# A change to a kernel

A Trainium2 kernel in raw Bass. Each change is traced through the code before it is run; then its result is given, and at the end why.

## The inputs

From the reference program:

~~~python
D_MODEL = 1024
BATCH = 1
SEQ = 256
DEPTH = 2
GRID_W = 64
CTX_LEN = 256
NA_HEADS = 8
NA_HEAD_DIM = 64
NA_WIN_ROWS = 8
NA_WIN_COLS = 16
NA_RPB_ROWS = 2 * NA_WIN_ROWS - 1
NA_RPB_COLS = 2 * NA_WIN_COLS - 1
GQA_HEADS = 8
GQA_KV_HEADS = 2
GQA_HEAD_DIM = 64
Q_BLOCK = 128
ROPE_THETA = 10000.0
HY_WIDTH = 512
HY_SHORT = 3
HY_FILTER_BANDS = 8
HY_FILTER_EMB = 1 + 2 * HY_FILTER_BANDS
HY_FILTER_HIDDEN = 64
HY_FAST_DECAY = 0.3
HY_SLOW_DECAY = 1.5
HY_DECAY_TARGET = 1e-2
PEER_HEADS = 8
PEER_NKEYS = 128
PEER_EXPERTS = PEER_NKEYS * PEER_NKEYS
PEER_DKEY = 256
PEER_TOPK = 16
PEER_CHUNK = 128
N_BRANCHES = 3
NA_WIDTH = NA_HEADS * NA_HEAD_DIM
GQA_Q_WIDTH = GQA_HEADS * GQA_HEAD_DIM
GQA_KV_WIDTH = GQA_KV_HEADS * GQA_HEAD_DIM
IN_SPLITS = (NA_WIDTH, NA_WIDTH, NA_WIDTH, GQA_Q_WIDTH, GQA_KV_WIDTH, GQA_KV_WIDTH, 3 * HY_WIDTH, N_BRANCHES * D_MODEL)
IN_COLS = sum(IN_SPLITS)
ALPHA = (2 * DEPTH) ** 0.25
BETA = (8 * DEPTH) ** -0.25
LN_EPS = 1e-5
RMS_EPS = 1e-6
~~~

The reference program's inputs, by name, type and shape:

~~~text
x: float32 [1, 256, 1024]
c: float32 [1, 1024]
ctx: float32 [1, 256, 1024]
c_ctx: float32 [1024]
w_ada: float32 [2, 1024, 6144]
b_ada: float32 [2, 6144]
w_in: float32 [2, 1024, 6912]
na_rpb: float32 [2, 8, 15, 31]
gqa_q_gain: float32 [2, 64]
gqa_k_gain: float32 [2, 64]
hy_short_w: float32 [2, 3, 1536]
hy_short_b: float32 [2, 1536]
hy_f_w1: float32 [2, 17, 64]
hy_f_b1: float32 [2, 64]
hy_f_freq1: float32 [2, 64]
hy_f_w2: float32 [2, 64, 64]
hy_f_b2: float32 [2, 64]
hy_f_freq2: float32 [2, 64]
hy_f_w3: float32 [2, 64, 1024]
hy_f_b3: float32 [2, 1024]
hy_bias: float32 [2, 512]
w_br_a: float32 [2, 512, 1024]
w_br_b: float32 [2, 512, 1024]
w_br_c: float32 [2, 512, 1024]
w_out: float32 [2, 1024, 1024]
ln1_g: float32 [2, 1024]
ln1_b: float32 [2, 1024]
peer_w_q: float32 [2, 1024, 2048]
peer_sub_keys: float32 [2, 2, 128, 128]
peer_u: float32 [2, 16384, 1024]
peer_v: float32 [2, 16384, 1024]
ln2_g: float32 [2, 1024]
ln2_b: float32 [2, 1024]
~~~

## The kernel

This version passes the check below. Parts that the changes do not touch are left out, as marked.

~~~python
import math
from contextlib import ExitStack
import numpy as np
import concourse.bass as bass
from concourse import mybir
f32 = mybir.dt.float32
u32 = mybir.dt.uint32
ALU = mybir.AluOpType
ACT = mybir.ActivationFunctionType
AX = mybir.AxisListType
P = 128
D = 1024
KT = D // P
DEPTH = 2
TX = 256
NT = 2 * TX // P
GRID_W = 64
ROWS = TX // GRID_W
HEADS, DH = 8, 64
KVH = 2
HY = 512
CT = HY // P
FREQ_TILES = 4
EMB, HID = 17, 64
RPB_R, RPB_C = 15, 31
PEER_H, NKEYS, TOPK = 8, 128, 16
HP = 2 * PEER_H
SLOTS = PEER_H * TOPK
EXPERTS = NKEYS * NKEYS
IN_COLS = 6912
ALPHA = (2 * DEPTH) ** 0.25
LN_EPS, RMS_EPS = 1e-5, 1e-6
SCALE = DH ** -0.5
BC = 512
MASKED = -1.0e30
LOWEST = -3.0e38
TWO_PI = 2.0 * math.pi
PI_A = 6.28125
PI_B = float(np.float32(np.round((TWO_PI - PI_A) * 2 ** 22) / 2 ** 22))
PI_C = TWO_PI - PI_A - PI_B
ROUNDER = 1.5 * 2.0 ** 23
PI_IN = 3.1415925
NB = 8
QA, KA, VA_, QB, KVB, X0, X1, XV, GATES = 0, 512, 1024, 1536, 2048, 2304, 2816, 3328, 3840
class Steps:
    def __init__(self, eng, sem):
        self.eng, self.sem, self.n = eng, sem, 0
    def __call__(self, ins):
        self.n += 1
        ins.then_inc(self.sem, 1)
        self.eng.wait_ge(self.sem, self.n)
def program(nc, a, scratch, out):
    ctx = ExitStack()
    with ctx:
        def sb(name, shape, dt=f32):
            return ctx.enter_context(nc.sbuf_tensor(name, shape, dt))
        def sem(name):
            return ctx.enter_context(nc.semaphore(name))
        arena = sb("arena", [P, 200 * 256])
        def at(kib, *dims, dt=None):
            n = int(np.prod(dims))
            o = int(kib * 256)
            assert o + n <= 200 * 256
            v = arena[:, o:o + n]
            if dt is not None:
                v = v.bitcast(dt)
            if len(dims) > 1:
                names = "abcde"[:len(dims)]
                v = v.rearrange(f"p ({' '.join(names)}) -> p {' '.join(names)}", **dict(zip(names, dims)))
            return v
        ps = ctx.enter_context(nc.psum_tensor("ps", [P, 8, 512], f32))
# ... lines 72 to 81 left out
        S = dict(nc=nc, a=a, scratch=scratch, out=out, sb=sb, sem=sem, at=at, ps=ps, x=x, ident=ident,
# ... lines 83 to 87 left out
            def _(pool):
                pool.memset(ident[:], 0.0).then_inc(setup_done, 1)
                pool.memset(ones[:], 1.0).then_inc(setup_done, 1)
                pool.memset(eps_ln[:], LN_EPS).then_inc(setup_done, 1)
                pool.memset(ones_but_first[:], 1.0).then_inc(setup_done, 1)
                pool.wait_ge(setup_done, 4)
                pool.memset(ones_but_first[0:1, :], 0.0).then_inc(setup_done, 1)
                pool.affine_select(out=ident[:], in_=ident[:], compare_op=ALU.not_equal, fill=1.0, base=0,
                                   pattern=[[-1, P]], channel_multiplier=1).then_inc(setup_done, 1)
                pool.wait_ge(setup_done, 6)
            @block.sync
            def _(sp):
                sp.dma_start(x[:, 0:2, :], a["x"][0].rearrange("(t p) d -> p t d", p=P)).then_inc(consts_loaded, 16)
                sp.dma_start(x[:, 2:4, :], a["ctx"][0].rearrange("(t p) d -> p t d", p=P)).then_inc(consts_loaded, 16)
                sp.dma_start(rope_cos[:], a["k_cos"]).then_inc(consts_loaded, 16)
                sp.dma_start(rope_sin[:], a["k_sin"]).then_inc(consts_loaded, 16)
                sp.dma_start(iota16[:], a["k_iota"]).then_inc(consts_loaded, 16)
                sp.wait_ge(consts_loaded, 80)
        for l in range(DEPTH):
            for stage in (modulation_and_filter, mixer, peer):
                own, sems = ExitStack(), []
                def stage_sem(name):
                    sems.append(nc.alloc_semaphore(name=name))
                    return sems[-1]
                with own:
                    stage(l, {**S, "sem": stage_sem, "own": own})
# ... lines 114 to 116 left out
def modulation_and_filter(l, S):
    nc, a, at, ps = S["nc"], S["a"], S["at"], S["ps"]
    def sem(name):
        return S["sem"](f"{name}_f{l}")
    NBLK = 6 * D // BC
    ring = at(32, 2, KT, BC)
    ksp = at(64, 6, HY)
    F = at(76, 4, 6, P)
    G = at(88, FREQ_TILES, TX)
# ... lines 126 to 151 left out
    SPECTRA = (0, 1, 3, 4, 5)
    N_LOADS = 14
    with nc.Block() as block:
        @block.sync
        def _(sp):
            for b in range(NBLK):
                if b >= 2:
                    sp.wait_ge(block_used, b - 1)
                sp.dma_start(ring[:, b % 2], a["w_ada"][l].rearrange("(p t) n -> p t n", t=KT)[:, :, b * BC:(b + 1) * BC]
                             ).then_inc(block_in[b % 2], 16)
            sp.wait_ge(ada_added, NBLK)
            sp.dma_start(S["scratch"]["mod"][l], brow[0:2, :]).then_inc(mod_stored, 16)
            sp.wait_ge(mod_stored, 16)
        @block.gpsimd
        def _(pool):
            pool.memset(hid[HID:HID + 1, 5, :], 1.0).then_inc(ones_row, 1)
            col = lambda name: a[name][l].rearrange("(h o) -> h o", o=1)
            for dst, src in ((cin[:, 0, :], a["c"][0].rearrange("(p t) -> p t", t=KT)),
                             (cin[:, 1, :], a["c_ctx"].rearrange("(p t) -> p t", t=KT)),
                             (zT[0:EMB, :], a["k_z"]), (w1[0:EMB, :], a["hy_f_w1"][l]), (w2[0:HID, :], a["hy_f_w2"][l]),
                             (vecs[0:HID, 0:1], col("hy_f_b1")), (vecs[0:HID, 1:2], col("hy_f_freq1")),
                             (vecs[0:HID, 2:3], col("hy_f_b2")), (vecs[0:HID, 3:4], col("hy_f_freq2")),
                             (w3[0:HID, :], a["hy_f_w3"][l]), (w3[HID:HID + 1, :], a["hy_f_b3"][l:l + 1, :]),
                             (dec, a["k_decay"]), (F, a["k_fwd"]),
                             (brow[0:2, :], a["b_ada"][l].partition_broadcast(2))):
                pool.dma_start(dst, src).then_inc(loaded, 16)
        @block.scalar
        def _(act):
            act.dma_start(G, a["k_inv"]).then_inc(inverse_in, 16)
            act.wait_ge(loaded, 16 * N_LOADS)
            act.activation(csig, cin, ACT.Sigmoid).then_inc(sig_ready, 1)
            for i in range(2):
                act.wait_ge(arg_ready, i + 1)
                act.activation(hid[0:HID, 4 + i], hid[0:HID, 0], ACT.Sin).then_inc(sin_ready, 1)
            for i in range(4):
                act.wait_ge(k_ready, i + 1)
                if i:
                    act.wait_ge(abs_used, i)
                act.activation(kabs, kk[:, i], ACT.Abs).then_inc(abs_ready, 1)
            act.wait_ge(inverse_in, 16)
        @block.vector
        def _(dve):
            step = Steps(dve, dve_step)
            dve.wait_ge(sig_ready, 1)
            dve.tensor_tensor(csilu, cin, csig, ALU.mult).then_inc(silu_ready, 1)
            arg, turns = hid[0:HID, 0], hid[0:HID, 1]
            def add_bias(b):
                part = b * BC // D
                dve.wait_ge(ada_ready, b + 1)
                dve.scalar_tensor_tensor(out=brow[0:2, b * BC:(b + 1) * BC], in0=ps[0:2, b % 2, :],
                                         scalar=1.0 if part in (1, 4) else 0.0, in1=brow[0:2, b * BC:(b + 1) * BC],
                                         op0=ALU.add, op1=ALU.add).then_inc(ada_added, 1)
            dve.wait_ge(loaded, 16 * N_LOADS)
            for i in range(2):
                dve.wait_ge(hidden_ps, i + 1)
                if i:
                    dve.wait_ge(sin_ready, i)
                step(dve.tensor_scalar(arg, ps[0:HID, 7, 0:TX], vecs[0:HID, 2 * i:2 * i + 1],
                                       vecs[0:HID, 2 * i + 1:2 * i + 2], ALU.add, ALU.mult))
                step(dve.tensor_scalar(turns, arg, 1.0 / TWO_PI, ROUNDER, ALU.mult, ALU.add))
                step(dve.tensor_scalar(turns, turns, ROUNDER, None, ALU.subtract))
                for part in (PI_A, PI_B, PI_C):
                    step(dve.scalar_tensor_tensor(out=arg, in0=turns, scalar=-part, in1=arg, op0=ALU.mult, op1=ALU.add))
                dve.tensor_scalar(arg, arg, PI_IN, -PI_IN, ALU.min, ALU.max).then_inc(arg_ready, 1)
                add_bias(i)
            for i in range(4):
                dve.wait_ge(k_ps, i + 1)
                dve.tensor_tensor(kk[:, i], ps[:, 2 + i, :], dec[:, i // 2], ALU.mult).then_inc(k_ready, 1)
            add_bias(2)
            dve.wait_ge(norm_ready, 1)
            step(dve.reciprocal(rnorm, ps[:, 6, :]))
            for n, m in enumerate(SPECTRA):
                dve.wait_ge(spec_ps, n + 1)
                dve.tensor_tensor(ksp[:, m], ps[:, 2 + n % 4, :], rnorm, ALU.mult).then_inc(spec_ready, 1)
            for b in range(3, NBLK):
                add_bias(b)
        @block.tensor
        def _(pe):
            def ada(b):
                pe.wait_ge(block_in[b % 2], 16 * (b // 2 + 1))
                if b >= 2:
                    pe.wait_ge(ada_added, b - 1)
                for k in range(KT):
                    last = pe.matmul(ps[0:2, b % 2, :], csilu[:, :, k], ring[:, b % 2, k, :],
                                     start=(k == 0), stop=(k == KT - 1))
                last.then_inc(ada_ready, 1)
                pe.wait_ge(ada_ready, b + 1)
                pe.sem_inc(block_used, 1)
            pe.wait_ge(loaded, 16 * N_LOADS)
            pe.matmul(ps[0:HID, 7, 0:TX], w1[0:EMB, :], zT[0:EMB, :], start=True, stop=True).then_inc(hidden_ps, 1)
            pe.wait_ge(silu_ready, 1)
            ada(0)
            pe.wait_ge(sin_ready, 1)
            pe.matmul(ps[0:HID, 7, 0:TX], w2[0:HID, :], hid[0:HID, 4, :], start=True, stop=True).then_inc(hidden_ps, 1)
            ada(1)
            pe.wait_ge(sin_ready, 2)
            pe.wait_ge(ones_row, 1)
            for i in range(4):
                t, half = i // 2, i % 2
                pe.matmul(ps[:, 2 + i, :], hid[0:HID + 1, 5, t * P:(t + 1) * P], w3[0:HID + 1, half * HY:(half + 1) * HY],
                          start=True, stop=True).then_inc(k_ps, 1)
            ada(2)
            for i in range(4):
                pe.wait_ge(abs_ready, i + 1)
                w = S["ones_but_first"] if i == 1 else S["ones"]
                ins = pe.matmul(ps[:, 6, :], w[:], kabs, start=(i == 0), stop=(i == 3))
                ins.then_inc(abs_used, 1)
            pe.wait_ge(abs_used, 4)
            pe.sem_inc(norm_ready, 1)
            pe.wait_ge(k_ready, 4)
            for n, m in enumerate(SPECTRA):
                if n >= 4:
                    pe.wait_ge(spec_ready, n - 3)
                for i in range(4):
                    last = pe.matmul(ps[:, 2 + n % 4, :], F[:, i, m, :], kk[:, i], start=(i == 0), stop=(i == 3))
                last.then_inc(spec_ps, 1)
            for b in range(3, NBLK):
                ada(b)
def layer_norm_tail(dve, act_sqrt, step, r, stats, mv, sd, gain, shift, dst):
    step(dve.bn_stats(stats[:, 0, :], r[:, 0:512]))
    step(dve.bn_stats(stats[:, 1, :], r[:, 512:1024]))
    dve_ins = dve.bn_aggr(mv, stats.rearrange("p a b -> p (a b)"))
    act_sqrt(dve_ins)
    step(dve.reciprocal(sd, sd))
    step(dve.tensor_scalar(r, r, mv[:, 0:1], sd, ALU.subtract, ALU.mult))
    step(dve.tensor_tensor(r, r, gain, ALU.mult))
    return dve.tensor_tensor(dst, r, shift, ALU.add)
def mixer(l, S):
    nc, a, at, ps, x, ident = S["nc"], S["a"], S["at"], S["ps"], S["x"], S["ident"]
    def sem(name):
        return S["sem"](f"{name}_m{l}")
    need_ctx = l < DEPTH - 1
    NS = 2 if need_ctx else 1
    NQ = NS * TX
    NQT = NQ // P
# ... lines 287 to 289 left out
    F = at(76, 4, 6, P)
    G = at(88, FREQ_TILES, TX)
# ... lines 292 to 318 left out
    resid = at(76, 2, D)
    sbn = lambda n, shape: S["own"].enter_context(nc.sbuf_tensor(f"{n}_m{l}", shape, f32))
# ... lines 321 to 331 left out
    N_IN = 14
# ... lines 333 to 335 left out
    N_SMALL = 4 + 4 + 1 + 2 + 1
# ... lines 337 to 357 left out
    N_CONV = 12
    def first_of(kind):
        return next(j for j, job in enumerate(jobs) if job[0] == kind)
    units = [(br, s, h) for br in "ab" for s in range(NS) for h in range(HEADS)]
    NV = 2 * len(units)
    def gt_index(t, part):
        return 2 * t + part if t < NQT else 2 * NQT + (t - NQT)
    def keys_of(s):
        return (0, 4) if s == 0 else (2, 2)
    T_LAG, E_LAG, O_LAG = 3, 3, 5
    with nc.Block() as block:
        @block.sync
        def _(sp):
            for i, (c0, w) in enumerate(zip(blocks, widths)):
                if i >= 2:
                    sp.wait_ge(block_used, i - 1)
                src = (a["w_in"][l].rearrange("(p k) n -> p k n", k=KT) if i < N_IN else
                       a["w_out"][l].rearrange("(k p) n -> p k n", p=P))
                sp.dma_start(ring[:, i % 2, :, 0:w], src[:, :, c0:c0 + w]
                             ).then_inc(block_in[i % 2], 16)
        @block.gpsimd
        def _(pool):
            mod = S["scratch"]["mod"][l]
            for i, part in enumerate((1, 0)):
                for s in range(2):
                    pool.dma_start(modc[:, i, s, :], mod[s, part * D:(part + 1) * D].rearrange("(p k) -> p k", k=KT)
                                   ).then_inc(small_in, 16)
            for j in range(3):
                pool.dma_start(convw[:, j, :], a["hy_short_w"][l, j].rearrange("(c p) -> p c", p=P),
                               allow_slow_non_contiguous=True).then_inc(small_in, 16)
            pool.dma_start(convw[:, 3, :], a["hy_short_b"][l].rearrange("(c p) -> p c", p=P),
                           allow_slow_non_contiguous=True).then_inc(small_in, 16)
            pool.dma_start(hyb[:], a["hy_bias"][l].rearrange("(c p) -> p c", p=P),
                           allow_slow_non_contiguous=True).then_inc(small_in, 16)
            pool.dma_start(gains[:, 0, :], a["gqa_q_gain"][l].partition_broadcast(P)).then_inc(small_in, 16)
            pool.dma_start(gains[:, 1, :], a["gqa_k_gain"][l].partition_broadcast(P)).then_inc(small_in, 16)
            pool.dma_start(mask[:], a["k_mask"]).then_inc(small_in, 16)
            n = HEADS * RPB_R
            pool.memset(pad[:], 0.0).then_inc(pad_cleared, 1)
            pool.wait_ge(pad_cleared, 1)
            pool.dma_start(pad[0:n, GRID_W - 16:GRID_W - 16 + RPB_C], a["na_rpb"][l].rearrange("h r c -> (h r) c")
                           ).then_inc(rpb_step, 16)
            pool.wait_ge(rpb_step, 16)
            sc = S["scratch"]["rpb"][l]
            padv = pad[0:n, 0:1]
            shifted = bass.AP(padv.tensor, padv.offset + GRID_W - 1, [list(padv.ap[0]), [-1, GRID_W], [1, GRID_W]])
            pool.dma_start(sc, shifted).then_inc(rpb_step, 16)
            pool.wait_ge(rpb_step, 32)
            for h in range(HEADS):
                for r in range(ROWS):
                    half, row = r % 2, h * RPB_R + 7 - r
                    pool.dma_start(bias[64 * half:64 * half + 64, h, r // 2, :].rearrange("p (a b) -> p a b", a=ROWS),
                                   sc[row:row + ROWS].rearrange("a p b -> p a b")).then_inc(bias_in, 16)
            pool.wait_ge(o_ready, len(units))
            brs = [a[n][l].rearrange("(k p) n -> p k n", p=P) for n in ("w_br_a", "w_br_b", "w_br_c")]
            pool.dma_start(wbr[0], brs[0]).then_inc(br_in[0], 16)
            pool.dma_start(wbr[1], brs[1]).then_inc(br_in[1], 16)
            for s in range(NS):
                pool.dma_start(g1[:, s, :], mod[s, 2 * D:3 * D].partition_broadcast(P)).then_inc(vec_in, 16)
            pool.dma_start(ln_g, a["ln1_g"][l].partition_broadcast(P)).then_inc(vec_in, 16)
            pool.dma_start(ln_b, a["ln1_b"][l].partition_broadcast(P)).then_inc(vec_in, 16)
            pool.wait_ge(br_ps, KT)
            pool.dma_start(wbr[0], brs[2]).then_inc(br_in[0], 16)
# ... lines 421 to 502 left out
        def _(dve):
# ... lines 504 to 543 left out
            dve.scalar_tensor_tensor(out=b3, in0=b3, scalar=1.0 / SCALE,
                                     in1=mask[:].unsqueeze(1).broadcast_to([P, HEADS * 2 * ROWS, GRID_W]),
                                     op0=ALU.mult, op1=ALU.add).then_inc(bias_ready, 1)
            for t in range(NT):
                h0 = 0 if t < NQT else 8
# ... lines 549 to 551 left out
                if h0:
                    step(dve.memset(ms[:, t, 0:8], 1.0))
            dve.tensor_scalar(ms[:], ms[:], 1.0 / DH, RMS_EPS, ALU.mult, ALU.add).then_inc(ms_ready, 1)
            dve.wait_ge(root_ready, 1)
            step(dve.reciprocal(rs[:], rs[:]))
# ... lines 557 to 600 left out
            for n in range(3 * KT):
# ... lines 602 to 606 left out
                else:
                    step(dve.tensor_tensor(sg[:, n % 2, :], sg[:, n % 2, :], ps[:, 2 + n % 2, 0:NQ], ALU.mult))
                    dve.tensor_tensor(mT[:, j, :], mT[:, j, :], sg[:, n % 2, :], ALU.add).then_inc(merged, 1)
            dve.wait_ge(vec_in, 16 * (NS + 2))
            for t in range(NQT):
# ... lines 612 to 618 left out
                def root(ins):
                    ins.then_inc(var_ready, 1)
                    dve.wait_ge(sd_ready, t + 1)
# ... lines 622 to 624 left out
        def _(pe):
# ... lines 626 to 632 left out
            def arrived(i):
                pe.wait_ge(block_in[i % 2], 16 * (i // 2 + 1))
            def done_with(ins, sem_, n):
                ins.then_inc(sem_, 1)
                pe.wait_ge(sem_, n)
                pe.sem_inc(block_used, 1)
            def job(j):
# ... lines 640 to 669 left out
            def u_spectrum(s):
                pe.wait_ge(un_ready, 2 * s + 2)
                if s >= 1:
                    pe.wait_ge(yspec_ready, s)
                for m in range(FREQ_TILES):
                    for t in range(2):
                        last = pe.matmul(ps[:, 2 + m, :], F[:, 2 * t, m, :], un[:, 2 * s + t, :],
                                         start=(t == 0), stop=(t == 1))
                last.then_inc(uspec_ps, 1)
            def y_time(s):
                pe.wait_ge(yspec_ready, s + 1)
                if s == 0:
                    pe.wait_ge(un_ready, NQT)
                else:
                    pe.wait_ge(hy_done, s)
                for c in range(CT):
                    for m in range(FREQ_TILES):
                        last = pe.matmul(ps[:, 6 + c // 2, (c % 2) * TX:(c % 2 + 1) * TX], ysp[:, m, c * P:(c + 1) * P],
                                         G[:, m, :], start=(m == 0), stop=(m == FREQ_TILES - 1))
                    if c % 2:
                        last.then_inc(ytime_ps, 1)
# ... lines 691 to 714 left out
            pe.wait_ge(gt_ready, gt_index(NT - 1, 1) + 1)
            pe.wait_ge(proj_act, len(jobs))
            pe.wait_ge(hy_done, NS)
            pe.wait_ge(bias_ready, 1)
            for v in range(NV + O_LAG + 1):
                if v < NV:
# ... lines 721 to 727 left out
                    pe.matmul(ps[:, v % 4, 0:n * P], q[r0:r0 + 64, h // 2, c0:c0 + P], kk[:, k0 * P:(k0 + n) * P],
                              start=True, stop=True).then_inc(scores_ps, 1)
                w = v - T_LAG
                if 0 <= w < NV:
# ... lines 732 to 739 left out
                if 0 <= o < NV and o % 2 == 1:
# ... lines 741 to 751 left out
                    last.then_inc(o_ps, 1)
            pe.wait_ge(o_ready, len(units))
            for n in range(3 * KT):
                b, j = n // KT, n % KT
# ... lines 756 to 778 left out
            for t in range(NQT):
                if t >= 2:
                    pe.wait_ge(out_read, t - 1)
                for half in range(2):
                    for k in range(KT):
                        last = pe.matmul(ps[:, 2 * (t % 2) + half, :], mT[:, k, t * P:(t + 1) * P], ring[:, half, k, :],
                                         start=(k == 0), stop=(k == KT - 1))
                last.then_inc(out_ps, 1)
def peer(l, S):
    nc, a, at, ps, x, ident = S["nc"], S["a"], S["at"], S["ps"], S["x"], S["ident"]
    def sem(name):
        return S["sem"](f"{name}_p{l}")
    last_layer = l == DEPTH - 1
    NQT = 2 if last_layer else 4
    NS = NQT // 2
    NQ = NQT * P
    hT = at(16, KT, NT * P)
    ring = at(32, 2, KT, BC)
    diag = at(32, NB, P)
    h2 = at(64, NT, D)
    s_all = at(80, NT, HP, NKEYS)
    s_left = at(112, HP, NKEYS)
    cand = at(120, PEER_H, TOPK * TOPK)
    cand_left = at(128, PEER_H, TOPK * TOPK)
    onehot = at(136, SLOTS, TOPK)
    resid = at(144, D)
    skn = at(148, 2, P)
    skT = at(149, 2, NKEYS)
    mod2 = at(152, 2, 2, D)
    g2 = at(152, 2, D)
    ln_g, ln_b = at(160, D), at(164, D)
    rows = at(168, NB, D)
    qT = at(168, 2, 4, NT * P)
    sbn = lambda n, shape, dt=f32: S["own"].enter_context(nc.sbuf_tensor(f"{n}_p{l}", shape, dt))
    tv = sbn("tv", [P, HP, TOPK])
# ... lines 814 to 816 left out
    bp = sbn("bp", [P, PEER_H, TOPK], u32)
    part_i = at(37, 2, SLOTS, dt=u32)
    part_f = at(38, 2, SLOTS)
    chosen = at(39, 2, SLOTS)
    gsum = sbn("gsum", [P, PEER_H])
    gate = at(40, 2, PEER_H, TOPK)
    idx = sbn("idx", [P, 2, SLOTS], u32)
    idx_now = sbn("idx_now", [P, 2, NB], u32)
    act_in = sbn("act_in", [P, SLOTS])
    act_out = sbn("act_out", [P, SLOTS])
    stats, mv, sd = sbn("stats", [P, 2, 6]), sbn("mv", [P, 2]), sbn("sd", [P, 1])
    block_in = [sem(f"wq_in{i}") for i in range(2)]
    block_used = sem("wq_used")
    mod_in, vec_in = sem("mod_in"), sem("vec_in")
    h_ready, ht_ps, ht_ready = sem("h_ready"), sem("ht_ps"), sem("ht_ready")
    key_in, key_ps, key_ready = sem("key_in"), sem("key_ps"), sem("key_ready")
    q_ps, q_ready, s_ps, s_ready = sem("q_ps"), sem("q_ready"), sem("s_ps"), sem("s_ready")
    exp_in, exp_out, idx_ready = sem("exp_in"), sem("exp_out"), sem("idx_ready")
    idx_copied, slot_free = sem("idx_copied"), sem("slot_free")
    gathered = [sem(f"gathered{b}") for b in range(NB)]
    h_in_ps = sem("h_in_ps")
    u_used, v_used = sem("u_rows_used"), sem("v_rows_used")
    gelu_ready, weight_ready, diag_ready = sem("gelu_ready"), sem("weight_ready"), sem("diag_ready")
    acc_read, var_ready, sd_ready, norm_done = sem("acc_read"), sem("var_ready"), sem("sd_ready"), sem("norm_done")
    stored = sem("stored")
    dve_step = sem("dve_step")
    U, V = 0, 1
    ITERS = SLOTS // (2 * NB)
    with nc.Block() as block:
        @block.sync
        def _(sp):
            mod = S["scratch"]["mod"][l]
            for s in range(NS):
                sp.dma_start(mod2[:, 0, s, :], mod[s, 4 * D:5 * D].partition_broadcast(P)).then_inc(mod_in, 16)
                sp.dma_start(mod2[:, 1, s, :], mod[s, 3 * D:4 * D].partition_broadcast(P)).then_inc(mod_in, 16)
            sp.dma_start(skn, a["peer_sub_keys"][l].rearrange("q k d -> k q d")).then_inc(key_in, 16)
            for b in range(4):
                if b >= 2:
                    sp.wait_ge(block_used, b - 1)
                sp.dma_start(ring[:, b % 2], a["peer_w_q"][l].rearrange("(k p) n -> p k n", p=P)[:, :, b * BC:(b + 1) * BC]
                             ).then_inc(block_in[b % 2], 16)
            sp.wait_ge(h_ready, NQT)
            for s in range(NS):
                sp.dma_start(g2[:, s, :], mod[s, 5 * D:6 * D].partition_broadcast(P)).then_inc(vec_in, 16)
            sp.dma_start(ln_g, a["ln2_g"][l].partition_broadcast(P)).then_inc(vec_in, 16)
            sp.dma_start(ln_b, a["ln2_b"][l].partition_broadcast(P)).then_inc(vec_in, 16)
            if last_layer:
                for t in range(NQT):
                    sp.wait_ge(norm_done, t + 1)
                    sp.dma_start(S["out"][0, t * P:(t + 1) * P, :], x[:, t, :]).then_inc(stored, 16)
                sp.wait_ge(stored, 16 * NQT)
        @block.gpsimd
        def _(pool):
            tables = [a["peer_u"].rearrange("l e d -> (l e) d"), a["peer_v"].rearrange("l e d -> (l e) d")]
            pool.wait_ge(s_ready, 4 * NQT)
            def gather(t, kind, i, first):
                for b in range(2 * NB):
                    if b % NB == 0:
                        pool.tensor_copy(idx_now[:, b // NB, :], idx[:, t % 2, bass.ds(i * (2 * NB) + b, NB)]
                                         ).then_inc(idx_copied, 1)
                        pool.wait_ge(idx_copied, (2 * t + kind) * 2 * ITERS + i * 2 + b // NB + 1)
                    if first and b < NB:
                        if kind == V:
                            pool.wait_ge(u_used, t * SLOTS + SLOTS - NB + b + 1)
                        elif t > 0:
                            pool.wait_ge(v_used, (t - 1) * SLOTS + SLOTS - NB + b + 1)
                    else:
                        pool.wait_ge(v_used if kind == V else u_used, i * (2 * NB) + (t * SLOTS + b - NB + 1))
                        pool.sem_inc(slot_free, 1)
                    pool.indirect_dma_start(out=rows[:, b % NB, :], out_offset=None, in_=tables[kind],
                                            in_offset=bass.IndirectOffsetOnAxis(ap=idx_now[:, b // NB, b % NB:b % NB + 1], axis=0),
                                            ).then_inc(gathered[b % NB], 16)
            for t in range(NQT):
                pool.wait_ge(idx_ready, t + 1)
                for kind in (U, V):
                    gather(t, kind, 0, True)
                    with pool.Fori(1, ITERS) as i:
                        gather(t, kind, i, False)
        @block.scalar
        def _(act):
            def scores_out(act, b):
                for t in range(NQT):
                    n = b * NQT + t
                    act.wait_ge(s_ps, n + 1)
                    act.activation(s_all[:, t, 4 * b:4 * b + 4, :], ps[:, 4 + n % 4, :].rearrange("p (a b) -> p a b", b=P),
                                   ACT.Copy).then_inc(s_ready, 1)
            def take_exp(act, t):
                act.wait_ge(exp_in, t + 1)
                act.activation(gate[:, t % 2], bv[:], ACT.Exp).then_inc(exp_out, 1)
            def take_root(act, t):
                act.wait_ge(var_ready, t + 1)
                act.activation(sd[:], mv[:, 1:2], ACT.Sqrt, bias=S["eps_ln"][:]).then_inc(sd_ready, 1)
            for n in range(2 * NQT):
                t, k0 = n // 2, 4 * (n % 2)
                act.wait_ge(ht_ps, n + 1)
                act.activation(hT[:, k0:k0 + 4, t * P:(t + 1) * P], ps[:, 4 + n % 4, :].rearrange("p (a b) -> p a b", b=P),
                               ACT.Copy).then_inc(ht_ready, 1)
            act.wait_ge(key_ps, 1)
            act.activation(skT, ps[:, 0, 0:2 * P].rearrange("p (a b) -> p a b", b=P), ACT.Copy).then_inc(key_ready, 1)
            for b in range(4):
                for c in range(4):
                    n = 4 * b + c
                    act.wait_ge(q_ps, n + 1)
                    if b >= 2 and c == 0:
                        act.wait_ge(s_ps, NQT * (b - 1))
                    act.activation(qT[:, b % 2, c, 0:NQ], ps[:, 2 + n % 2, 0:NQ], ACT.Copy).then_inc(q_ready, 1)
                if b >= 1:
                    scores_out(act, b - 1)
            scores_out(act, 3)
            for t in range(NQT):
                if t == 0:
                    take_exp(act, 0)
                if t > 0:
                    act.wait_ge(u_used, t * SLOTS)
                act.activation(ps[:, 0, :], h2[:, t, 0:512], ACT.Copy)
                act.activation(ps[:, 1, :], h2[:, t, 512:1024], ACT.Copy).then_inc(h_in_ps, 1)
                act.wait_ge(u_used, (t + 1) * SLOTS)
                act.activation(act_out[:], act_in[:], ACT.Gelu).then_inc(gelu_ready, 1)
                act.wait_ge(weight_ready, t + 1)
                def diagonals(i, first):
                    for b in range(NB):
                        if not (first and t == 0):
                            act.wait_ge(v_used, i * NB + (t * SLOTS + b - NB + 1))
                        act.activation(diag[:, b, :], ident[:], ACT.Copy, scale=act_out[:, bass.ds(i * NB + b, 1)]
                                       ).then_inc(diag_ready, 1)
                diagonals(0, True)
                with act.Fori(1, SLOTS // NB) as i:
                    diagonals(i, False)
                if t + 1 < NQT:
                    take_exp(act, t + 1)
                if t > 0:
                    take_root(act, t - 1)
            take_root(act, NQT - 1)
        @block.vector
        def _(dve):
            step = Steps(dve, dve_step)
            dve.wait_ge(mod_in, 32 * NS)
            for t in range(NQT):
                step(dve.tensor_tensor(h2[:, t, :], x[:, t, :], mod2[:, 0, t // 2, :], ALU.mult))
                dve.tensor_tensor(h2[:, t, :], h2[:, t, :], mod2[:, 1, t // 2, :], ALU.add).then_inc(h_ready, 1)
            def best16(values, left, top, pos, n):
                for j in range(n):
# ... lines 959 to 970 left out
            def top_k(t):
                best16(s_all[:, t], s_left, tv[:], ti[:], HP)
                step(dve.tensor_copy(tif, ti[:]))
                pair = lambda z, p: z.rearrange("p (h q) k -> p h q k", q=2)[:, :, p, :]
                shape = [P, PEER_H, TOPK, TOPK]
                step(dve.tensor_tensor(cand.rearrange("p h (i j) -> p h i j", i=TOPK),
                                       pair(tv[:], 0).unsqueeze(3).broadcast_to(shape),
                                       pair(tv[:], 1).unsqueeze(2).broadcast_to(shape), ALU.add))
                best16(cand, cand_left, bv[:], bp[:], PEER_H)
                step(dve.tensor_copy(gsum[:], bv[:, :, 0]))
                dve.tensor_tensor(bv[:], bv[:], gsum[:].unsqueeze(2).broadcast_to([P, PEER_H, TOPK]), ALU.subtract
                                  ).then_inc(exp_in, 1)
                pos = bp[:].rearrange("p h k -> p (h k)")
                dve.tensor_scalar(part_i[:, 0, :], pos, 4, None, ALU.logical_shift_right)
                step(dve.tensor_scalar(part_i[:, 1, :], pos, 15, None, ALU.bitwise_and))
                step(dve.tensor_copy(part_f, part_i))
                for p in range(2):
                    step(dve.tensor_tensor(onehot, part_f[:, p, :].unsqueeze(2).broadcast_to([P, SLOTS, TOPK]),
                                           S["iota16"][:].unsqueeze(1).broadcast_to([P, SLOTS, TOPK]), ALU.is_equal))
                    oh = onehot.rearrange("p (h k) j -> p h k j", h=PEER_H)
                    step(dve.tensor_tensor(oh, oh, pair(tif, p).unsqueeze(2).broadcast_to(shape), ALU.mult))
                    step(dve.tensor_reduce(chosen[:, p, :], onehot, AX.X, ALU.add))
                step(dve.tensor_scalar(chosen[:, 0, :], chosen[:, 0, :], float(NKEYS), float(l * EXPERTS), ALU.mult, ALU.add))
                step(dve.tensor_tensor(chosen[:, 0, :], chosen[:, 0, :], chosen[:, 1, :], ALU.add))
                dve.tensor_copy(idx[:, t % 2, :], chosen[:, 0, :]).then_inc(idx_ready, 1)
                dve.wait_ge(exp_out, t + 1)
                step(dve.tensor_reduce(gsum[:], gate[:, t % 2], AX.X, ALU.add))
                step(dve.reciprocal(gsum[:], gsum[:]))
                step(dve.tensor_tensor(gate[:, t % 2], gate[:, t % 2],
                                       gsum[:].unsqueeze(2).broadcast_to([P, PEER_H, TOPK]), ALU.mult))
            dve.wait_ge(s_ready, 4 * NQT)
            top_k(0)
            dve.wait_ge(vec_in, 16 * (NS + 2))
            def take_sum(t):
                if t > 0:
                    dve.wait_ge(norm_done, t)
                dve.wait_ge(v_used, (t + 1) * SLOTS)
                dve.tensor_tensor(resid, ps[:, 2:4, :].rearrange("p a b -> p (a b)"), g2[:, t // 2, :], ALU.mult
                                  ).then_inc(acc_read, 1)
            def finish(t):
                dve.wait_ge(acc_read, t + 1)
                step(dve.scalar_tensor_tensor(out=resid, in0=x[:, t, :], scalar=ALPHA, in1=resid, op0=ALU.mult, op1=ALU.add))
                def root(ins):
                    ins.then_inc(var_ready, 1)
                    dve.wait_ge(sd_ready, t + 1)
                layer_norm_tail(dve, root, step, resid, stats[:], mv[:], sd[:], ln_g, ln_b, x[:, t, :]).then_inc(norm_done, 1)
            for t in range(NQT):
                dve.wait_ge(h_in_ps, t + 1)
                if t > 0:
                    take_sum(t - 1)
                    dve.wait_ge(diag_ready, t * SLOTS)
                def dot(i):
                    for b in range(NB):
                        dve.wait_ge(gathered[b], i * 16 + 16 * (t * 2 * (SLOTS // NB) + 1))
                        dve.scalar_tensor_tensor(out=rows[:, b, :], in0=rows[:, b, :], scalar=1.0,
                                                 in1=ps[:, 0:2, :].rearrange("p a b -> p (a b)"),
                                                 op0=ALU.mult, op1=ALU.mult,
                                                 accum_out=act_in[:, bass.ds(i * NB + b, 1)]).then_inc(u_used, 1)
                with dve.Fori(0, SLOTS // NB) as i:
                    dot(i)
                dve.wait_ge(gelu_ready, t + 1)
                dve.tensor_tensor(act_out[:], act_out[:], gate[:, t % 2].rearrange("p h k -> p (h k)"), ALU.mult
                                  ).then_inc(weight_ready, 1)
                if t + 1 < NQT:
                    top_k(t + 1)
                if t > 0:
                    finish(t - 1)
            take_sum(NQT - 1)
            finish(NQT - 1)
            dve.wait_ge(norm_done, NQT)
        @block.tensor
        def _(pe):
            for n in range(2 * NQT):
                t, k0 = n // 2, 4 * (n % 2)
                pe.wait_ge(h_ready, t + 1)
                if n >= 4:
                    pe.wait_ge(ht_ready, n - 3)
                for k in range(4):
                    last = pe.transpose(ps[:, 4 + n % 4, k * P:(k + 1) * P], h2[:, t, (k0 + k) * P:(k0 + k + 1) * P], ident[:])
                last.then_inc(ht_ps, 1)
            pe.wait_ge(key_in, 16)
            for q in range(2):
                last = pe.transpose(ps[:, 0, q * P:(q + 1) * P], skn[:, q, :], ident[:])
            last.then_inc(key_ps, 1)
            pe.wait_ge(ht_ready, 2 * NQT)
            pe.wait_ge(key_ready, 1)
            def scores(b):
                pe.wait_ge(q_ready, 4 * (b + 1))
                for t in range(NQT):
                    n = b * NQT + t
                    if n >= 4:
                        pe.wait_ge(s_ready, n - 3)
                    for c in range(4):
                        last = pe.matmul(ps[:, 4 + n % 4, c * P:(c + 1) * P], qT[:, b % 2, c, t * P:(t + 1) * P],
                                         skT[:, c % 2, :], start=True, stop=True)
                    last.then_inc(s_ps, 1)
            for b in range(4):
                pe.wait_ge(block_in[b % 2], 16 * (b // 2 + 1))
                for c in range(4):
                    n = 4 * b + c
                    if n >= 2:
                        pe.wait_ge(q_ready, n - 1)
                    for k in range(KT):
                        last = pe.matmul(ps[:, 2 + n % 2, 0:NQ], ring[:, b % 2, k, c * P:(c + 1) * P], hT[:, k, 0:NQ],
                                         start=(k == 0), stop=(k == KT - 1))
                    last.then_inc(q_ps, 1)
                pe.wait_ge(q_ps, 4 * (b + 1))
                pe.sem_inc(block_used, 1)
                if b >= 1:
                    scores(b - 1)
            scores(3)
            for t in range(NQT):
                if t > 0:
                    pe.wait_ge(acc_read, t)
                def add_rows(i, first, last):
                    for b in range(NB):
                        pe.wait_ge(gathered[b], i * 16 + 16 * ((2 * t + 1) * (SLOTS // NB) + 1))
                        pe.wait_ge(diag_ready, i * NB + (t * SLOTS + b + 1))
                        for n in range(2):
                            ins = pe.matmul(ps[:, 2 + n, :], diag[:, b, :], rows[:, b, n * 512:(n + 1) * 512],
                                            start=first and b == 0, stop=last and b == NB - 1)
                        ins.then_inc(v_used, 1)
                add_rows(0, True, False)
                with pe.Fori(1, SLOTS // NB - 1) as i:
                    add_rows(i, False, False)
                add_rows(SLOTS // NB - 1, False, True)
_INS = ['x', 'c', 'ctx', 'c_ctx', 'w_ada', 'b_ada', 'w_in', 'na_rpb', 'gqa_q_gain', 'gqa_k_gain', 'hy_short_w',
        'hy_short_b', 'hy_f_w1', 'hy_f_b1', 'hy_f_freq1', 'hy_f_w2', 'hy_f_b2', 'hy_f_freq2', 'hy_f_w3', 'hy_f_b3',
        'hy_bias', 'w_br_a', 'w_br_b', 'w_br_c', 'w_out', 'ln1_g', 'ln1_b', 'peer_w_q', 'peer_sub_keys', 'peer_u',
        'peer_v', 'ln2_g', 'ln2_b']
def _constants():
    f = np.float32
    L = TX
    t = np.linspace(0.0, 1.0, L, dtype=f)
    w = (f(2.0 * math.pi) * np.arange(L, dtype=f) / f(L)).astype(f)
    bands = np.linspace(1e-4, 7.0, 8, dtype=f)
    wb = (w[:, None] * bands[None]).astype(f)
    z = np.concatenate([t[:, None], np.cos(wb), -np.sin(wb)], axis=-1).astype(f)
    lo, hi = math.log(1e-2) / 1.5, math.log(1e-2) / 0.3
    deltas = np.abs(np.linspace(lo, hi, HY, dtype=f))
    decay = np.exp((-t[:, None] * deltas[None]).astype(f)).astype(f)
    N = 2 * L
    n = np.arange(L)
# ... lines 1114 to 1132 left out
    half = DH // 2
# ... lines 1134 to 1147 left out
    return {
        "k_z": ar(z.T), "k_decay": ar(decay.reshape(2, P, HY).transpose(1, 0, 2)), "k_fwd": ar(fwd), "k_inv": ar(inv),
        "k_cos": ar(cos), "k_sin": ar(sin), "k_mask": ar(np.concatenate([mask, mask])),
        "k_iota": ar(np.tile(np.arange(TOPK), (P, 1))),
    }
def kernel(**inputs):
# ... lines 1154 to 1157 left out
    for name, v in [(n, inputs[n]) for n in _INS] + list(_constants().items()):
        v = np.ascontiguousarray(v)
        arrays[f"in_{name}"] = v
        aps[name] = nc.dram_tensor(f"in_{name}", v.shape, mybir.dt.from_np(v.dtype), kind="ExternalInput").ap()
    out = nc.dram_tensor("out_x", (1, TX, D), f32, kind="ExternalOutput").ap()
    scratch = {
        "mod": [nc.dram_tensor(f"mod{l}", (2, 6 * D), f32, kind="Internal").ap() for l in range(DEPTH)],
        "rpb": [nc.dram_tensor(f"rpb{l}", (HEADS * RPB_R, GRID_W, GRID_W), f32, kind="Internal").ap() for l in range(DEPTH)],
# ... lines 1166 to 1170 left out
~~~

## The check

Each version is built for the chip and then run in the instruction-level simulator with its race detector on. The run must end, and the outputs must be finite and agree with the reference within bounds. A version can fail by a data race, a semaphore race, a deadlock, NaN or inf, wrong values, a read of memory that it has not written, or a refusal by the build. The simulator fills memory that was never written with NaN and refuses most reads of bytes that still belong to an earlier tile.

## Change 1, to the kernel above

~~~diff
--- before.py
+++ after.py
@@ -801,7 +801,7 @@
     cand = at(120, PEER_H, TOPK * TOPK)
     cand_left = at(128, PEER_H, TOPK * TOPK)
     onehot = at(136, SLOTS, TOPK)
-    resid = at(144, D)
+    resid, resid2 = at(144, D), at(44, D)
     skn = at(148, 2, P)
     skT = at(149, 2, NKEYS)
     mod2 = at(152, 2, 2, D)
@@ -835,13 +835,24 @@
     idx_copied, slot_free = sem("idx_copied"), sem("slot_free")
     gathered = [sem(f"gathered{b}") for b in range(NB)]
     h_in_ps = sem("h_in_ps")
-    u_used, v_used = sem("u_rows_used"), sem("v_rows_used")
+    u_used, v_by_pe, v_by_dve = sem("u_rows_used"), sem("v_rows_by_pe"), sem("v_rows_by_dve")
     gelu_ready, weight_ready, diag_ready = sem("gelu_ready"), sem("weight_ready"), sem("diag_ready")
     acc_read, var_ready, sd_ready, norm_done = sem("acc_read"), sem("var_ready"), sem("sd_ready"), sem("norm_done")
     stored = sem("stored")
     dve_step = sem("dve_step")
     U, V = 0, 1
-    ITERS = SLOTS // (2 * NB)
+    TURNS = SLOTS // NB
+    SHARED = 6
+    DVE_BUFS = (1, 4, 6)
+    PE_BUFS = tuple(b for b in range(NB) if b not in DVE_BUFS)
+    PE_ROWS = SHARED * NB + (TURNS - SHARED) * len(PE_BUFS)
+    DVE_ROWS = (TURNS - SHARED) * len(DVE_BUFS)
+    def v_used(t, turn, b, shared):
+        if not shared:
+            return v_by_pe, turn * NB + (t * PE_ROWS + b + 1)
+        mine, sem_, rows_ = (PE_BUFS, v_by_pe, PE_ROWS) if b in PE_BUFS else (DVE_BUFS, v_by_dve, DVE_ROWS)
+        before = t * rows_ + (SHARED * NB if b in PE_BUFS else 0)
+        return sem_, turn * len(mine) + (before - SHARED * len(mine) + mine.index(b) + 1)
     with nc.Block() as block:
         @block.sync
         def _(sp):
@@ -869,29 +880,38 @@
         def _(pool):
             tables = [a["peer_u"].rearrange("l e d -> (l e) d"), a["peer_v"].rearrange("l e d -> (l e) d")]
             pool.wait_ge(s_ready, 4 * NQT)
-            def gather(t, kind, i, first):
+            def gather(t, kind, i, first=False, shared=(False, False)):
                 for b in range(2 * NB):
-                    if b % NB == 0:
-                        pool.tensor_copy(idx_now[:, b // NB, :], idx[:, t % 2, bass.ds(i * (2 * NB) + b, NB)]
+                    turn, buf = b // NB, b % NB
+                    if buf == 0:
+                        pool.tensor_copy(idx_now[:, turn, :], idx[:, t % 2, bass.ds(i * (2 * NB) + b, NB)]
                                          ).then_inc(idx_copied, 1)
-                        pool.wait_ge(idx_copied, (2 * t + kind) * 2 * ITERS + i * 2 + b // NB + 1)
-                    if first and b < NB:
+                        pool.wait_ge(idx_copied, i * 2 + ((2 * t + kind) * TURNS + turn + 1))
+                    if first and turn == 0:
                         if kind == V:
                             pool.wait_ge(u_used, t * SLOTS + SLOTS - NB + b + 1)
                         elif t > 0:
-                            pool.wait_ge(v_used, (t - 1) * SLOTS + SLOTS - NB + b + 1)
+                            pool.wait_ge(*v_used(t - 1, TURNS - 1, buf, True))
                     else:
-                        pool.wait_ge(v_used if kind == V else u_used, i * (2 * NB) + (t * SLOTS + b - NB + 1))
+                        if kind == U:
+                            pool.wait_ge(u_used, i * (2 * NB) + (t * SLOTS + b - NB + 1))
+                        else:
+                            pool.wait_ge(*v_used(t, i * 2 + (turn - 1), buf, shared[turn]))
                         pool.sem_inc(slot_free, 1)
-                    pool.indirect_dma_start(out=rows[:, b % NB, :], out_offset=None, in_=tables[kind],
-                                            in_offset=bass.IndirectOffsetOnAxis(ap=idx_now[:, b // NB, b % NB:b % NB + 1], axis=0),
-                                            ).then_inc(gathered[b % NB], 16)
+                    pool.indirect_dma_start(out=rows[:, buf, :], out_offset=None, in_=tables[kind],
+                                            in_offset=bass.IndirectOffsetOnAxis(ap=idx_now[:, turn, buf:buf + 1], axis=0),
+                                            ).then_inc(gathered[buf], 16)
             for t in range(NQT):
                 pool.wait_ge(idx_ready, t + 1)
-                for kind in (U, V):
-                    gather(t, kind, 0, True)
-                    with pool.Fori(1, ITERS) as i:
-                        gather(t, kind, i, False)
+                gather(t, U, 0, first=True)
+                with pool.Fori(1, TURNS // 2) as i:
+                    gather(t, U, i)
+                gather(t, V, 0, first=True)
+                with pool.Fori(1, SHARED // 2) as i:
+                    gather(t, V, i)
+                gather(t, V, SHARED // 2, shared=(False, True))
+                with pool.Fori(SHARED // 2 + 1, TURNS // 2) as i:
+                    gather(t, V, i, shared=(True, True))
         @block.scalar
         def _(act):
             def scores_out(act, b):
@@ -933,19 +953,24 @@
                 act.wait_ge(u_used, (t + 1) * SLOTS)
                 act.activation(act_out[:], act_in[:], ACT.Gelu).then_inc(gelu_ready, 1)
                 act.wait_ge(weight_ready, t + 1)
-                def diagonals(i, first):
-                    for b in range(NB):
-                        if not (first and t == 0):
-                            act.wait_ge(v_used, i * NB + (t * SLOTS + b - NB + 1))
+                def diagonals(i, bufs, before):
+                    for b in bufs:
+                        if before:
+                            act.wait_ge(*v_used(before[0], before[1], b, before[2]))
                         act.activation(diag[:, b, :], ident[:], ACT.Copy, scale=act_out[:, bass.ds(i * NB + b, 1)]
                                        ).then_inc(diag_ready, 1)
-                diagonals(0, True)
-                with act.Fori(1, SLOTS // NB) as i:
-                    diagonals(i, False)
+                for b in range(NB):
+                    last_turn = None if t == 0 else (t - 1, TURNS - 1, True) if b in PE_BUFS else (t - 1, SHARED - 1, False)
+                    diagonals(0, (b,), last_turn)
+                with act.Fori(1, SHARED) as i:
+                    diagonals(i, range(NB), (t, i - 1, False))
                 if t + 1 < NQT:
                     take_exp(act, t + 1)
                 if t > 0:
                     take_root(act, t - 1)
+                diagonals(SHARED, PE_BUFS, (t, SHARED - 1, False))
+                with act.Fori(SHARED + 1, TURNS) as i:
+                    diagonals(i, PE_BUFS, (t, i - 1, True))
             take_root(act, NQT - 1)
         @block.vector
         def _(dve):
@@ -1004,11 +1029,26 @@
             def take_sum(t):
                 if t > 0:
                     dve.wait_ge(norm_done, t)
-                dve.wait_ge(v_used, (t + 1) * SLOTS)
-                dve.tensor_tensor(resid, ps[:, 2:4, :].rearrange("p a b -> p (a b)"), g2[:, t // 2, :], ALU.mult
+                dve.wait_ge(v_by_pe, (t + 1) * PE_ROWS)
+                dve.wait_ge(v_by_dve, (t + 1) * DVE_ROWS)
+                dve.tensor_tensor(resid, ps[:, 2:4, :].rearrange("p a b -> p (a b)"), g2[:, t // 2, :], ALU.mult)
+                dve.tensor_tensor(resid2, ps[:, 4:6, :].rearrange("p a b -> p (a b)"), g2[:, t // 2, :], ALU.mult
                                   ).then_inc(acc_read, 1)
+            def add_rows(t, i, first=False):
+                acc = ps[:, 4:6, :].rearrange("p a b -> p (a b)")
+                for n, b in enumerate(DVE_BUFS):
+                    dve.wait_ge(gathered[b], i * 16 + 16 * ((2 * t + 1) * TURNS + 1))
+                    w = act_out[:, bass.ds(i * NB + b, 1)]
+                    if first and n == 0:
+                        ins = dve.tensor_scalar(acc, rows[:, b, :], w, None, ALU.mult)
+                    else:
+                        dve.wait_ge(v_by_dve, i * len(DVE_BUFS) + (t * DVE_ROWS - SHARED * len(DVE_BUFS) + n))
+                        ins = dve.scalar_tensor_tensor(out=acc, in0=rows[:, b, :], scalar=w, in1=acc,
+                                                       op0=ALU.mult, op1=ALU.add)
+                    ins.then_inc(v_by_dve, 1)
             def finish(t):
                 dve.wait_ge(acc_read, t + 1)
+                step(dve.tensor_tensor(resid, resid, resid2, ALU.add))
                 step(dve.scalar_tensor_tensor(out=resid, in0=x[:, t, :], scalar=ALPHA, in1=resid, op0=ALU.mult, op1=ALU.add))
                 def root(ins):
                     ins.then_inc(var_ready, 1)
@@ -1018,15 +1058,15 @@
                 dve.wait_ge(h_in_ps, t + 1)
                 if t > 0:
                     take_sum(t - 1)
-                    dve.wait_ge(diag_ready, t * SLOTS)
+                    dve.wait_ge(diag_ready, t * PE_ROWS)
                 def dot(i):
                     for b in range(NB):
-                        dve.wait_ge(gathered[b], i * 16 + 16 * (t * 2 * (SLOTS // NB) + 1))
+                        dve.wait_ge(gathered[b], i * 16 + 16 * (t * 2 * TURNS + 1))
                         dve.scalar_tensor_tensor(out=rows[:, b, :], in0=rows[:, b, :], scalar=1.0,
                                                  in1=ps[:, 0:2, :].rearrange("p a b -> p (a b)"),
                                                  op0=ALU.mult, op1=ALU.mult,
                                                  accum_out=act_in[:, bass.ds(i * NB + b, 1)]).then_inc(u_used, 1)
-                with dve.Fori(0, SLOTS // NB) as i:
+                with dve.Fori(0, TURNS) as i:
                     dot(i)
                 dve.wait_ge(gelu_ready, t + 1)
                 dve.tensor_tensor(act_out[:], act_out[:], gate[:, t % 2].rearrange("p h k -> p (h k)"), ALU.mult
@@ -1035,6 +1075,10 @@
                     top_k(t + 1)
                 if t > 0:
                     finish(t - 1)
+                dve.wait_ge(weight_ready, t + 1)
+                add_rows(t, SHARED, first=True)
+                with dve.Fori(SHARED + 1, TURNS) as i:
+                    add_rows(t, i)
             take_sum(NQT - 1)
             finish(NQT - 1)
             dve.wait_ge(norm_done, NQT)
@@ -1082,18 +1126,22 @@
             for t in range(NQT):
                 if t > 0:
                     pe.wait_ge(acc_read, t)
-                def add_rows(i, first, last):
-                    for b in range(NB):
-                        pe.wait_ge(gathered[b], i * 16 + 16 * ((2 * t + 1) * (SLOTS // NB) + 1))
-                        pe.wait_ge(diag_ready, i * NB + (t * SLOTS + b + 1))
-                        for n in range(2):
-                            ins = pe.matmul(ps[:, 2 + n, :], diag[:, b, :], rows[:, b, n * 512:(n + 1) * 512],
-                                            start=first and b == 0, stop=last and b == NB - 1)
-                        ins.then_inc(v_used, 1)
-                add_rows(0, True, False)
-                with pe.Fori(1, SLOTS // NB - 1) as i:
-                    add_rows(i, False, False)
-                add_rows(SLOTS // NB - 1, False, True)
+                def add_rows(i, bufs, turn_rows, before, first=False, last=False):
+                    for n, b in enumerate(bufs):
+                        pe.wait_ge(gathered[b], i * 16 + 16 * ((2 * t + 1) * TURNS + 1))
+                        pe.wait_ge(diag_ready, i * turn_rows + (before + n + 1))
+                        for half in range(2):
+                            ins = pe.matmul(ps[:, 2 + half, :], diag[:, b, :], rows[:, b, half * 512:(half + 1) * 512],
+                                            start=first and n == 0, stop=last and n == len(bufs) - 1)
+                        ins.then_inc(v_by_pe, 1)
+                all_, own = range(NB), len(PE_BUFS)
+                before = t * PE_ROWS + SHARED * (NB - own)
+                add_rows(0, all_, NB, t * PE_ROWS, first=True)
+                with pe.Fori(1, SHARED) as i:
+                    add_rows(i, all_, NB, t * PE_ROWS)
+                with pe.Fori(SHARED, TURNS - 1) as i:
+                    add_rows(i, PE_BUFS, own, before)
+                add_rows(TURNS - 1, PE_BUFS, own, before, last=True)
 _INS = ['x', 'c', 'ctx', 'c_ctx', 'w_ada', 'b_ada', 'w_in', 'na_rpb', 'gqa_q_gain', 'gqa_k_gain', 'hy_short_w',
         'hy_short_b', 'hy_f_w1', 'hy_f_b1', 'hy_f_freq1', 'hy_f_w2', 'hy_f_b2', 'hy_f_freq2', 'hy_f_w3', 'hy_f_b3',
         'hy_bias', 'w_br_a', 'w_br_b', 'w_br_c', 'w_out', 'ln1_g', 'ln1_b', 'peer_w_q', 'peer_sub_keys', 'peer_u',
~~~

### Trace

1. Hunks in order.
 - Arena: new `resid2 = at(44, D)`, 44 to 48 KiB.
 - Semaphores: `v_used` splits into `v_by_pe` and `v_by_dve`. Constants are TURNS=16, SHARED=6, DVE_BUFS=(1,4,6), PE_BUFS=(0,2,3,5,7), PE_ROWS=48+50=98, DVE_ROWS=30.
 - Pool: `gather` gets `shared` flags and V is split into four parts.
 - ACT: `diagonals` is split, with exp and root placed between the halves.
 - DVE: `take_sum` reads banks 2-3 and 4-5. New `add_rows` accumulates in banks 4-5, and `finish` adds `resid2`.
 - PE: `add_rows` takes fewer buffers from turn 6 on.

2. Does `v_used` return the right counts?
 - Unshared: `turn*8 + t*98 + b + 1`. Turn 5, b=7, t=0 gives 48, all the common rows.
 - Shared PE: `turn*5 + (t*98+48-30+idx+1)`. Turn 6, idx 0 gives 49; turn 15, idx 4 gives 75+18+5=98.
 - Shared DVE: `turn*3 + (t*30-18+idx+1)`. Turn 6 gives 1; turn 15, idx 2 gives 45-18+3=30.
 - All agree with the increment order. Constants can be negative (-17), but the sum never is. The earlier code already had -7 there.

3. Pool, U for t.
 - Turn 0 waits `v_used(t-1, 15, buf, True)`, the last user of each buffer, on DVE for 1, 4, 6 and on PE for the rest.
 - Turn 1 (b=8) waits u_used t*128+1, and i=7 (b=15) waits 112+t*128+8, which is the turn-14 use.
 - V turn 0 waits u_used t*128+121+b.

4. Pool, V.
 - i=0: turn 1 waits PE turn 0.
 - i=1,2: turns 2 to 5 wait turns 1 to 4, unshared.
 - i=3 has `shared=(False, True)`: turn 6 waits turn 5 on PE, including buffers 1, 4, 6, whose last reader was indeed PE. Turn 7 waits turn 6 on each owner.
 - i=4..7: turns 8 to 15 wait turns 7 to 14, shared. No buffer is overwritten early.
 - `idx_copied` at i*2+(2t+kind)*16+turn+1 matches two copies per call over eight calls.
 - Is `idx_now` rewritten under a running gather? The slot for turn T was last read by gathers of turn T-2, and turn T-1 waited on the users of all eight, each of which had waited on `gathered`. That also holds at the U/V and t boundaries.

5. `gathered[b]` values: V turn i needs 16*((2t+1)*16+1+i), and both PE and DVE use that form. Only one gather per buffer is in flight, because the next issue waits for the consumer. Two DMAs therefore cannot share a count, the hazard that the Trainium skill gives in "DMA: Bandwidth & Descriptors".

6. ACT diagonals.
 - t=0, turn 0: no waits, as the diag slots are fresh. Their arena bytes held ring blocks, whose reads preceded the scores.
 - Turns 1 to 5 wait turn i-1 on PE.
 - Turn 6 waits turn 5, only PE_BUFS.
 - i=7: turn 6 gives 30+18+idx+1=49+idx, right. i=15 is likewise right.
 - t=1, turn 0: PE_BUFS wait turn 15 (94+idx). Buffers 1, 4, 6 wait `(t-1, 5, False)`, which gives 42, 45, 47, the last PE reads of those diag slots.
 - Increments per t: 48+50=98, which matches DVE's `wait_ge(diag_ready, t * PE_ROWS)`.

7. PE waits on diag_ready.
 - Turn 0: t*98+n+1.
 - Turn 6: 30+t*98+18+n+1=49+n. Turn 15: 75+18+5=98.
 - `start` is set only at turn 0, n=0, once for each of banks 2 and 3, and `stop` at the last. The groups lie in separate banks, so no zero region is shared.

8. DVE accumulation.
 - Turn 6, n=0 writes with `tensor_scalar`, overwriting whatever the scores left, so no NaN comes from the first term.
 - n=1 waits 18+t*30-18+1=t*30+1; i=7, n=0 waits t*30+3. Each read-modify-write follows the completion of the one before.
 - Legality: output is fp32 PSUM, `rows` is SBUF, `acc` is the single PSUM tensor input and `w` is an SBUF pointer scalar. That meets the PSUM page's limit of one tensor input. The span covers two banks, and TensorE's one-bank limit does not name DVE.

9. Who else touches banks 4 and 5? PE transposes and scores write them and ACT reads them; DVE passed `wait_ge(s_ready, 4 * NQT)` before the loop. In the loop ACT writes only 0 and 1 and PE only 2 and 3. No collision is reachable.

10. `take_sum`: the banks 2-3 read into `resid` has no increment, and the second instruction carries `acc_read`. Can PE restart bank 2 while the first still reads? DVE is strict FIFO, and the second's completion comes after the first's. The unchanged `part_i` pair has the same shape, with only the second instruction stepped. `finish` waits acc_read before reading both sums, then steps the add. `resid2` is not rewritten before `norm_done`.

11. `act_out`: DVE now reads it late in turn t. Could ACT's Gelu for t+1 overwrite it? That Gelu waits u_used (t+2)*128, produced by `dot` after `take_sum(t)` waited v_by_dve (t+1)*30, so every read has finished. The DVE gate multiply is seen by `add_rows` through the new wait on weight_ready.

12. Deadlock through the moved work?
 - At t, ACT does turns 0 to 5, then waits exp_in t+2 and var_ready t. Turns 0 to 5 need only PE and Pool.
 - DVE meanwhile runs `top_k(t+1)`, raising exp_in, then waits exp_out, then `finish(t-1)` and sd_ready. ACT answers both in that order before its second half.
 - DVE then enters `add_rows`. Pool at turn 7, buffer 1 waits DVE turn 6, whose row was gathered already. PE at t needs acc_read t, raised before `dot`. For the last t there is no exp, and the final root follows the diagonals while DVE does its take_sum. No cycle appears.

13. `idx[:, t%2]` is rewritten by top_k(t+2), after the U gathers of t+1, so Pool has left t. The gate halves behave likewise.

14. Space: `resid2` lies over the second part of ring block 0, read only before the scores, and clear of diag (32-36), 37 to 41 and h2 (64). Lines 814 to 816, perhaps placing `ti` and `tif`, are left out, so their placement is unseen. One extra semaphore is small beside the 256 on the core, of which some are reserved. Registers for the extra Fori loops and the form `i - 1` are the builder's business and unseen.

15. Weighing: no fault was found. The riskiest new access is DVE's reuse of banks 4-5 together with buffers 1, 4, 6 changing hands at turn 6. It is closed by `wait_ge(s_ready, 4 * NQT)` and by `gather(t, V, SHARED // 2, shared=(False, True))`. The remaining risk is in unseen arena lines and the builder's expressions. The forecast is a pass.

Verdict before the run: it passes the check (chance of passing: 86 in 100).

### Result

The version passed the check.

## Why change 1 passed

A near version deadlocked:

~~~text
DeadlockException: Deadlock detected!
simulate(): machine quiescent with 8 timeline(s) still parked — deadlock:
  Core 0: ACT waits for PE, PE waits for PL, PL waits for DVE, DVE waits for ACT.
  The program has branches, so an instruction said to be still to come may never run.
  Core 0: ACT is stuck at I-15261 (FusedRegOps, just before kernel.py:960): v_rows_by_pe_p0 (Sem132) is 54 and must be >= 55. PE I-8970 (Matmult, kernel.py:1134) adds 1 on each pass of its loop, and PE is stuck in that loop at I-8973; 87 more instructions would add to it.
[cut]
~~~

From that version to this one:

~~~diff
--- before.py
+++ after.py
@@ -965,11 +965,11 @@
                 with act.Fori(1, SHARED) as i:
                     diagonals(i, range(NB), (t, i - 1, False))
-                diagonals(SHARED, PE_BUFS, (t, SHARED - 1, False))
-                with act.Fori(SHARED + 1, TURNS) as i:
-                    diagonals(i, PE_BUFS, (t, i - 1, True))
                 if t + 1 < NQT:
                     take_exp(act, t + 1)
                 if t > 0:
                     take_root(act, t - 1)
+                diagonals(SHARED, PE_BUFS, (t, SHARED - 1, False))
+                with act.Fori(SHARED + 1, TURNS) as i:
+                    diagonals(i, PE_BUFS, (t, i - 1, True))
             take_root(act, NQT - 1)
         @block.vector
~~~

The place that could most easily have broken is ACT's order inside one pass over t. From turn 7 on, Pool's refill of buffers 1, 4 and 6 needs DVE. DVE reaches `add_rows(t, SHARED, first=True)` only after `top_k(t + 1)`, which holds `dve.wait_ge(exp_out, t + 1)`, with the next t as its argument.

Here `take_exp(act, t + 1)` and `take_root(act, t - 1)` stand before `diagonals(SHARED, PE_BUFS, ...)`, so ACT answers DVE first. The work ahead of them, turns 0 to 5, waits only on rows that PE uses.

The near version put both calls after the last diagonals loop. Its message fits t=0. ACT needs `v_rows_by_pe_p0` at 55, since 35+18+1+1 = 55 is buffer 2 of turn 7, and it is asking for the diagonal of turn 8. The count is 54: buffer 0 of turn 7 was used. PE lacks the row for buffer 2. Likely Pool is held at buffer 1 of turn 7, whose wait is `v_by_dve` at 1. DVE sits, likely, on `exp_out` at 2, which ACT had yet to give.

The rule is from the code: each engine runs its waits in program order, and the message shows the ring closed. Data reuse is guarded by `v_used`, whose owner changes at `shared=(False, True)`.

The trace in hindsight. The forecast was right. Step 12 decided it: it placed exp and root between ACT's two halves, followed DVE through `top_k(t+1)` and `finish(t-1)`, and found that Pool's wait at turn 7, buffer 1 is met by a row already gathered. That is the link on which the near version's ring turned. Steps 2, 4, 6, 7 and 8 recount correctly. No step's conclusion is false. Steps 6 and 14 are loose where they put the ring's reads before the scores: PE runs `scores(0)` and `scores(1)` before it reads the last ring block, and only the last scores, `scores(2)` and `scores(3)`, and what waits for them come after every ring read, which is enough here. The pass settles, for the simulator, step 14's doubts about the arena lines left out, registers and loop expressions. Step 10's order of the two `take_sum` instructions raised no race report there; the pass does not settle it for the chip.

To carry over. When part of one engine's work moves to another engine that shares its buffers, check that whatever the new worker waits for before it starts is issued ahead of any instruction that needs the new worker's progress.
